# A change to a kernel

A Trainium2 kernel in Tile. Each change is traced through the code before it is run; then its result is given, and at the end why.

## The inputs

From the reference program:

~~~python
D_MODEL = 1024
BATCH = 1
SEQ = 1024
DEPTH = 2
N_MIXERS = 2
CONV_WIDTH = 31
HGRN_HEADS = 8
HGRN_DK = D_MODEL // HGRN_HEADS
HGRN_DV = D_MODEL // HGRN_HEADS
FORGET_DIM = HGRN_HEADS * HGRN_DK
CHUNK = 64
D_FF = 4 * D_MODEL
N_CONV_LAYERS = (DEPTH + 1) // 2
N_HGRN_LAYERS = DEPTH // 2
EPS = 1e-6
kernel_name = "hybrid_conformer_hgrn2_adaln_encoder"
_drawn_inputs = setup_inputs
def setup_inputs(seed: int = 0) -> dict:
    key = jax.random.key(seed)
    ks = jax.random.split(key, 20)
    f32 = jnp.float32
    D = D_MODEL
    def nrm(k, shape, scale):
        return jax.random.normal(k, shape, f32) * scale
    return {
        "x": nrm(ks[0], (BATCH, SEQ, D), 1.0),
        "c": nrm(ks[1], (BATCH, D), 1.0),
        "norm1_g": 1.0 + nrm(ks[2], (DEPTH, D), 0.05),
        "norm2_g": 1.0 + nrm(ks[3], (DEPTH, D), 0.05),
        "ada_w": nrm(ks[4], (DEPTH, D, 6 * D), 0.5 * D ** -0.5),
        "ada_b": nrm(ks[5], (DEPTH, 6 * D), 0.01),
        "mlp_w1": nrm(ks[6], (DEPTH, D, D_FF), D ** -0.5),
        "mlp_w2": nrm(ks[7], (DEPTH, D_FF, D), D_FF ** -0.5),
        "conv_w_in": nrm(ks[8], (N_CONV_LAYERS, D, 2 * D), D ** -0.5),
        "conv_dw_w": nrm(ks[9], (N_CONV_LAYERS, CONV_WIDTH, D), CONV_WIDTH ** -0.5),
        "conv_dw_b": nrm(ks[10], (N_CONV_LAYERS, D), 0.01),
        "conv_ln_g": 1.0 + nrm(ks[11], (N_CONV_LAYERS, D), 0.05),
        "conv_ln_b": nrm(ks[12], (N_CONV_LAYERS, D), 0.01),
        "conv_w_out": nrm(ks[13], (N_CONV_LAYERS, D, D), D ** -0.5),
        "hgrn_w_in": nrm(ks[14], (N_HGRN_LAYERS, D, 5 * D), D ** -0.5),
        "hgrn_lb_logits": nrm(ks[15], (DEPTH, FORGET_DIM), 0.5),
        "hgrn_gn_g": 1.0 + nrm(ks[16], (N_HGRN_LAYERS, D), 0.05),
        "hgrn_w_out": nrm(ks[17], (N_HGRN_LAYERS, D, D), D ** -0.5),
        "final_g": 1.0 + nrm(ks[18], (D,), 0.05),
    }
def setup_inputs(seed=0):
    import zlib
    import numpy as np
    out = dict(_drawn_inputs(seed))
    spreads = {}
    factors = {'norm1_g': 3.638,
     'conv_dw_b': 8.0,
     'conv_ln_g': 4.896,
     'conv_ln_b': 8.0,
     'hgrn_lb_logits': 6.935,
     'hgrn_gn_g': 6.413}
    for name, (base, spread) in spreads.items():
        noise = np.random.default_rng([zlib.crc32(name.encode()), seed]).standard_normal(out[name].shape)
        drawn = base * np.exp(spread * noise) if base else spread * noise
        out[name] = __import__('jax').numpy.asarray(drawn.astype(out[name].dtype))
    for name, factor in factors.items():
        out[name] = (out[name] * factor).astype(out[name].dtype)
    return out
~~~

## The kernel

This version passes the check below. Parts that the changes do not touch are left out, as marked.

~~~python
import itertools
import concourse.bass as bass
import numpy as np
from concourse import mybir
F32 = mybir.dt.float32
F32R = mybir.dt.float32r
U8 = mybir.dt.uint8
I32 = mybir.dt.int32
AF = mybir.ActivationFunctionType
ALU = mybir.AluOpType
P = 128
D = 1024
T = 1024
NB = D // P
H = 512
# ... lines 16 to 22 left out
LEVELS = [1, 2, 4, 8, 16, 32, 64]
GATES = [[], [0], [], [1], [], [2], [], [3], [4, 5, 6, 7]]
QUOTA = [5] + [17] * 7 + [5, 10, 10, 10, 10, 10, 13]
NORM = 3
VSPLIT = 72
AT = [(1, 0, 8), (2, 0, 5), (2, 0, 6)]
DN = 202
DV = 172
NWIN = 3
G = 256
NG = D // G
PASS = [range(0, 5), range(5, 8)]
KEPT = [3, 4]
# ... lines 36 to 49 stand in the diff
SN = [(2, 1), (2, 2), (2, 4)]
SQ = [(1, 1), (1, 2), (1, 4)]
KEEP = 3
QT = 256
AW = 8
PW = [("co", 3), ("co", 4)]
_VECS = [("c", 8), ("norm1_g", 16), ("norm2_g", 16), ("conv_dw_b", 8), ("conv_ln_g", 8), ("conv_ln_b", 8),
         ("hgrn_lb_logits", 16), ("hgrn_gn_g", 8), ("final_g", 8)]
VOFF = {}
_o = 0
# ... lines 60 to 63 left out
class K:
    def __init__(self, tc, ins, out):
        self.tc, self.nc, self.ins, self.out = tc, tc.nc, ins, out
        self.uid = self.ndg = 0
        self.pin = self.pins = False
        self.turn = {"acc": 0, "aux": 0}
        self.pq = self.kept = None
    def nm(self, s):
        self.uid += 1
        return f"{s}_{self.uid}"
    def t512(self, s="t"):
        return self.tp.tile([P, H], F32, tag="t", name=self.nm(s))
    def bank(self, tag):
# ... lines 77 to 83 left out
    def plan(self):
# ... lines 85 to 95 left out
        for ps in range(len(PASS)):
            for g in range(NG):
                for k in range(0, NB, 2):
                    L.append((("ci", ps, g, k // 2), [w_in[:, k + i, :, g * G:(g + 1) * G] for i in range(2)], "whole"))
        out("co", i["conv_w_out"][0])
        for l in range(2):
            if l == 1:
                hw = i["hgrn_w_in"][0]
                for h in range(NH + 1):
                    for part in (1, 2, 0):
                        if h < NH:
                            L.append((("hi", h, part), [col(hw, part * NB + h)], "std"))
                    for k in range(2 if h < NH and h % 2 == 0 else 0):
                        c = 3 * D + h * P
                        L.append((("hv", h, k), [rows(hw[k * H:(k + 1) * H, c:c + 2 * P])], "std"))
                    for g in GATES[h]:
                        L.append((("hi", g, 4), [col(hw, 4 * NB + g)], "std"))
                out("ho", i["hgrn_w_out"][0])
            w1 = i["mlp_w1"][l]
            for p in range(NPAIR):
                c = slice(2 * p * P, (2 * p + 2) * P)
                L.append((("w1", l, p), [rows(w1[k * KH * P:(k + 1) * KH * P, c]) for k in range(2)], "pair"))
        self.wlist = L
        self.windex = {e[0]: j for j, e in enumerate(L)}
        self.extra = {("co", b): ("sp", "a") for b in (3, 4)}
        self.wnext = self.fnext = 0
        self.raws = {}
        self.wready = {}
        self.wdram = {}
    def raw(self):
        return self.wp.tile([P, 1024], F32, tag="raw", name=self.nm("raw"), bufs=4)
    def fetch(self, upto):
        while self.fnext <= min(upto, len(self.wlist) - 1):
            key, aps, kind = self.wlist[self.fnext]
            self.raws[key] = []
            if kind == "whole":
                raw = self.raw()
                for i, ap in enumerate(aps):
                    self.nc.sync.dma_start(out=raw[:, self.hs(i)].rearrange("p (h n) -> p h n", h=2), in_=ap)
                self.raws[key].append(raw)
                self.fnext += 1
                continue
            for ap in aps:
                raw = self.raw()
                self.nc.sync.dma_start(out=raw.rearrange("p (k n) -> p k n", n=ap.shape[-1]), in_=ap)
                self.raws[key].append(raw)
            self.fnext += 1
    def prep(self, upto):
# ... lines 144 to 149 stand in the diff
                                "pair": self.prep_pair}[kind](key, aps, raws, kind)
            self.wnext += 1
    def wtiles(self, key):
        pool, tag = self.extra.get(key, ("wp", "w"))
        bufs = {} if key in self.extra else {"bufs": 6}
        return [getattr(self, pool).tile([P, 1024], F32R, tag=tag, name=self.nm(t), **bufs) for t in ("wh", "wl")]
    def prep_std(self, key, aps, raws, kind):
        nc = self.nc
        raw = raws[0]
        n = aps[0].shape[-1]
        wh, wl = self.wtiles(key)
        nc.scalar.copy(out=wh, in_=raw)
        eng = nc.gpsimd if key in PW else nc.vector
        eng.tensor_tensor(out=wl, in0=raw, in1=wh.bitcast(F32), op=ALU.subtract)
        if kind == "whole":
            return wh, wl
        if kind == "spill":
            self.wdram[key] = [self.dp.tile([P, 1024], F32, tag=t, name=t) for t in (self.nm("wd"), self.nm("wd"))]
            for d, w in zip(self.wdram[key], (wh, wl)):
                nc.sync.dma_start(out=d, in_=w.bitcast(F32))
        return [(wh[:, k * n:(k + 1) * n], wl[:, k * n:(k + 1) * n]) for k in range(1024 // n)]
    def prep_again(self, key, aps, raws, kind):
        w = self.wtiles(key)
# ... lines 173 to 204 stand in the diff
        return self.wready[key]
    def mm3(self, ps, w, cols, acts, among=None):
        n = len(acts)
        for k in range(n):
            hi, lo = acts[k][:, 0], acts[k][:, 1]
            wh, wl = (t[:, cols] for t in w[k])
            if among and k in among:
                among[k]()
            m = self.nc.tensor.matmul(ps, wh, hi, start=(k == 0), stop=False)
            if among and k in among:
                self.tc.keep_in_program_order(m)
            self.nc.tensor.matmul(ps, wh, lo, start=False, stop=False)
            self.nc.tensor.matmul(ps, wl, hi, start=False, stop=(k == n - 1))
    def mm3_paced(self, ps, w, acts, swap=False):
        n = len(acts)
        for k in range(n):
            hi, lo = acts[k] if swap else (acts[k][:, 0], acts[k][:, 1])
            wh, wl = w[k]
            for i, (a, b) in enumerate(((wh, hi), (wh, lo), (wl, hi))):
                m = self.nc.tensor.matmul(ps, a, b, start=(k == 0 and i == 0), stop=(k == n - 1 and i == 2))
                if self.pin or self.pins and k + i == 0:
# ... lines 226 to 228 left out
    def split(self, dst, src, eng=None):
        self.nc.scalar.copy(out=dst[:, 0], in_=src)
        return (eng or self.nc.vector).tensor_tensor(out=dst[:, 1], in0=src, in1=dst[:, 0].bitcast(F32),
                                                     op=ALU.subtract)
    def setup(self):
# ... lines 234 to 247 left out
        self.AB = cp.tile([P, 2, 2, NB], F32, name="AB")
        self.cond = cp.tile([P, NB], F32, name="cond")
# ... lines 250 to 252 left out
    def V(self, name, layer=0):
        o = VOFF[name] + layer * NB
        return self.vec[:, o:o + NB]
    def setup_late(self):
        nc, sp = self.nc, self.sp
# ... lines 258 to 262 left out
        raw = None
        for i in range(n + 2):
            if i % 4 == 0:
                raw = self.raw()
                w = min(4, n + 2 - i) * G
                nc.sync.dma_start(out=raw[:, 0:w], in_=self.ins["dft"][:, i * G:i * G + w])
            src = raw[:, i % 4 * G:i % 4 * G + (G if i < n else DV)]
            hi, lo = (self.F[i][:, e].rearrange("p c f -> p (c f)") if i < n else self.Gm[:, e, i - n] for e in range(2))
            nc.scalar.copy(out=hi, in_=src)
            nc.vector.tensor_tensor(out=lo, in0=src, in1=hi.bitcast(F32), op=ALU.subtract)
        self.W = sp.tile([P, 2, D], F32, name="W")
# ... lines 274 to 281 left out
    def load_masks(self):
        nc = self.nc
        self.masks = self.sp.tile([P, len(LEVELS), P], U8, name="masks", bufs=1)
        st = self.raw()[:, 0:len(LEVELS) * P]
        nc.sync.dma_start(out=st, in_=self.ins["masks"])
        nc.scalar.copy(out=self.masks.rearrange("p l t -> p (l t)"), in_=st)
# ... lines 288 to 304 left out
    def ada_tile(self, bufs):
        if bufs == "raw":
            return self.raw()
        if bufs:
            return self.sp.tile([P, D], F32, tag="aw", name=self.nm("aw"), bufs=bufs)
        return self.hp.tile([P, D], F32, tag="h", name=self.nm("aw"))
    def cond_rows(self, bufs):
        nc = self.nc
        out = self.sp.tile([P, D], F32, tag="cond", name=self.nm("cond"), bufs=1) if bufs else self.ada_tile(bufs)
        if self.kept is not None:
            nc.sync.dma_start(out=out, in_=self.kept.broadcast_to([P, D]))
            return out
        self.kept = self.dp.tile([1, D], F32, name="kept")
        for s in range(2):
            c, v = (self.t512(t)[0:1] for t in ("c", "silu"))
            nc.sync.dma_start(out=c, in_=self.ins["c"][:, self.hs(s)])
            nc.scalar.activation(out=v, in_=c, func=AF.Sigmoid)
            nc.vector.tensor_tensor(out=v, in0=c, in1=v, op=ALU.mult)
            ps = self.acc()
            nc.tensor.matmul(ps, self.ones_m[0:1], v, start=True, stop=True)
# ... lines 325 to 336 stand in the diff
                                                   accum_out=m)
                if layer == 0 and part == 1:
                    self.tc.keep_in_program_order(i)
            else:
                nc.gpsimd.tensor_tensor(out=raw, in0=raw, in1=cond, op=ALU.mult)
                if late:
                    yield
                i = nc.scalar.activation(out=raw, in_=raw, func=AF.Copy, accum_out=m)
                if late:
                    self.tc.keep_in_program_order(i)
            if eng == "vector" or layer == part // 2 == 0:
                self.ada_done(layer, part, m, b, 1)
            elif b == NB - 1:
                self.ada_done(layer, part, self.mod[:, layer, part], 0, NB, nc.gpsimd)
            if not late:
                yield
    def ada_pe(self, layer, part):
        nc = self.nc
        ps = [self.acc() for _ in range(2)]
        for k in range(NB):
            raw = self.ada_tile(0)
            nc.sync.dma_start(out=raw, in_=self.ins["ada_w"][k * P:(k + 1) * P, :])
            for j in range(2):
                m = nc.tensor.matmul(ps[j][0:1], self.cond[:, k:k + 1], raw[:, self.hs(j)],
                                     start=(k == 0), stop=(k == NB - 1))
                self.tc.keep_in_program_order(m)
# ... lines 363 to 371 left out
    def ada_done(self, layer, part, src, b, n, eng=None):
# ... lines 373 to 375 left out
        eng = eng or nc.vector
        eng.tensor_tensor(out=m, in0=src, in1=self.adab[:, o:o + n], op=ALU.add)
        if part in (1, 4):
# ... lines 379 to 385 left out
    def adas(self, items, bufs):
        cond = self.cond_rows(bufs)
        for layer, part in items:
# ... lines 389 to 397 left out
        for _ in range(3):
# ... lines 399 to 401 left out
    def newton(self, ps, n=4):
# ... lines 403 to 407 left out
    def spread(self, r, bank=None, pin=False):
# ... lines 409 to 419 left out
    def token_sums(self, ps, sq, pin=False):
# ... lines 421 to 425 left out
    def sumsq(self, srcs, npool=0, late=False):
# ... lines 427 to 429 left out
        for i in sorted(range(len(srcs)), key=lambda i: (i % n, i)):
# ... lines 431 to 435 left out
            eng, acc = (nc.vector, a) if i < n else (nc.gpsimd, pa)
# ... lines 437 to 445 left out
    def hs(self, s):
        return s if isinstance(s, slice) else slice(s * H, (s + 1) * H)
    def stages(self, srcs, npool=0, ps=None, bank=None, pool=None):
        st = {}
        acc = None
        n = srcs[0].shape[-1]
        for i, x in enumerate(srcs):
# ... lines 453 to 455 left out
            if i:
                eng = self.nc.gpsimd if i < npool else self.nc.vector
# ... lines 458 to 460 left out
        def sums():
# ... lines 462 to 466 left out
    def norm_among(self, layer, s, B, at):
        sums, spread, st = self.stages(self.xs(s)[::-1] if s else self.xs(s))
# ... lines 469 to 486 left out
    def norm_mod(self, layer, n, s, r):
        ts, res = [], []
        for b in range(NB + 2):
# ... lines 490 to 494 left out
            if b >= 2:
                h, i = self.mod_split(layer, n, b - 2, ts[b - 2])
                self.tc.keep_in_program_order(i)
                res.append(h)
        return res
    def pieces(self, pool, tag, bufs):
        t = [pool.tile([P, 2, H], F32, tag=tag, name=self.nm("ts"), bufs=bufs) for _ in range(KH // 2)]
        return [t[k // 2][:, k % 2] for k in range(KH)]
    def two(self):
        return self.sp.tile([P, 2, H], F32, tag="c", name=self.nm("c"), bufs=CB)
    def mlp_norm(self, layer, s, r, B):
        nc, sp = self.nc, self.sp
        pin = self.tc.keep_in_program_order
        shift = self.mod[:, layer, 3]
        sh1, sh2 = ([shift[:, j * KH + k:j * KH + k + 1] for k in range(KH)] for j in range(2))
        def scale(j, dst):
            for k in range(KH):
                b = j * KH + k
                i = nc.vector.scalar_tensor_tensor(out=dst[k], in0=self.x[b][:, self.hs(s)],
                                                   scalar=self.AB[:, layer, 1, b:b + 1], in1=r,
                                                   op0=ALU.mult, op1=ALU.mult)
# ... lines 516 to 563 stand in the diff
            if s:
                self.tc.keep_in_program_order(i)
    def start(self):
        nc = self.nc
        cond = self.cond_rows(AW)
        for s in range(2):
            self.load_x(s)
        scale = self.ada(0, 1, cond, lambda: self.ada_tile(AW), "vector")
        ps = self.aux()
        for s in range(2):
            sums, _, _ = self.stages(self.xs(s), ps=ps[:, 4 * s:], pool=self.sp)
            sums()
        r = self.newton(ps, 8)
        rs = [self.spread(r[:, 4 * s:4 * s + 4], pin=True) for s in range(2)]
        for _ in scale:
            pass
        self.ada_pe(0, 0)
        h = [[self.hp.tile([P, 2, H], F32R, tag="h", name=self.nm("h")) for _ in range(NB)] for _ in range(2)]
        def scale(b, s, c):
            t = self.t512("h")[:, c]
            nc.vector.scalar_tensor_tensor(out=t, in0=self.x[b][:, self.hs(s)][:, c], scalar=self.AB[:, 0, 0, b:b + 1],
                                           in1=rs[s][:, c], op0=ALU.mult, op1=ALU.mult)
            return b, s, c, t
        def split(b, s, c, t):
            bias = self.gcol(0, 0, b)
            hi, lo = (h[s][b][:, e, c] for e in range(2))
            nc.scalar.activation(out=hi, in_=t, func=AF.Identity, bias=bias)
            nc.vector.scalar_tensor_tensor(out=lo, in0=t, scalar=bias, in1=hi.bitcast(F32),
                                           op0=ALU.add, op1=ALU.subtract)
        first = (PASS[0].stop - 4) * P
# ... lines 594 to 605 left out
    def residual(self, ps, layer, part, b, s):
        x = self.x[b][:, self.hs(s)]
        self.nc.vector.scalar_tensor_tensor(out=x, in0=ps, scalar=self.gcol(layer, part, b), in1=x,
                                            op0=ALU.mult, op1=ALU.add)
    def conv_in(self, ps, g, h, U):
        nc = self.nc
        banks = {t: self.acc() if i < 3 else self.mbank() for i, t in enumerate(PASS[ps])}
        for kp in range(NB // 2):
            wh, wl = self.weights(("ci", ps, g, kp))
            for k in range(2 * kp, 2 * kp + 2):
                a, b = (w[:, self.hs(k % 2)] for w in (wh, wl))
                for t, bank in banks.items():
                    c = slice(t % 4 * P, (t % 4 + 1) * P)
                    hi, lo = (h[t // 4][k][:, e, c] for e in range(2))
                    nc.tensor.matmul(bank, hi, a, start=(k == 0), stop=False)
                    nc.tensor.matmul(bank, hi, b, start=False, stop=False)
                    nc.tensor.matmul(bank, lo, a, start=False, stop=(k == NB - 1))
            if kp < NB // 2 - 1:
                yield
        for t, bank in banks.items():
            w = self.t512("u")
            nc.scalar.activation(out=w[:, 0:G], in_=bank[:, G:], func=AF.Sigmoid)
            nc.vector.tensor_tensor(out=w[:, G:], in0=bank[:, 0:G], in1=w[:, 0:G], op=ALU.mult)
            if t in KEPT:
                u = self.ukept[g * len(KEPT) + KEPT.index(t)]
            else:
                u = self.sp.tile([P, 2, G], F32R, tag="u", name=self.nm("u"), bufs=4)
            nc.scalar.copy(out=u[:, 0], in_=w[:, G:])
            nc.vector.tensor_tensor(out=u[:, 1], in0=w[:, G:], in1=u[:, 0].bitcast(F32), op=ALU.subtract)
            U[g, t] = u
        yield
    def mbank(self):
        return self.mu.tile([P, H], F32, tag="mu", name=self.nm("mu"))
    def forward(self, s, g, U):
        nc = self.nc
        Y = []
        for j in range(NWIN):
            ps = self.aux()
            ts = [(i, 4 * s + t) for i, (w, t) in enumerate(SHIFTS) if w == j and 0 <= 4 * s + t < NB]
            for c in range(2):
                out = ps[:, c * G:(c + 1) * G]
                for n, (i, t) in enumerate(ts):
                    fh, fl = (self.F[i][:, e, c] for e in range(2))
                    hi, lo = (U[g, t][:, e] for e in range(2))
                    nc.tensor.matmul(out, fh, hi, start=(n == 0), stop=False)
                    nc.tensor.matmul(out, fh, lo, start=False, stop=False)
# ... lines 652 to 663 left out
    def backward(self, s, g, Y, ys, sums):
# ... lines 665 to 673 left out
        for b in range(G // P):
            y = self.yp.tile([P, H], F32, tag="y", name=self.nm("y"))
            n = g * G // P + b
            bias = self.V("conv_dw_b")[:, n:n + 1]
            nc.scalar.activation(out=y, in_=banks[b], func=AF.Identity, bias=bias)
            if n == 1:
                sums.append(self.qp.tile([P, H], F32, tag="sq", name=self.nm("ysum")))
# ... lines 681 to 683 left out
    def conv_norm(self, ys, sums, s, z):
# ... lines 685 to 688 left out
        m = self.t512("mu")
        nc.scalar.copy(out=m, in_=mu)
        a = [None, None]
        for b in sorted(range(NB), key=lambda b: (b % len(CPOOL), b in CPOOL)):
            y = ys[b]
            pool = b in CPOOL
            eng = nc.gpsimd if pool else nc.vector
            eng.tensor_tensor(out=y, in0=y, in1=m if pool else mu, op=ALU.subtract)
            sq = (self.t512("sq") if a[pool] or pool else self.qp.tile([P, H], F32, tag="sq", name=self.nm("sq")))
            nc.scalar.activation(out=sq, in_=y, func=AF.Square)
            if a[pool] is None:
                a[pool] = sq
            else:
                eng.tensor_tensor(out=a[pool], in0=a[pool], in1=sq, op=ALU.add)
            if b % 3 == 0:
                yield
        nc.vector.tensor_tensor(out=a[0], in0=a[0], in1=a[1], op=ALU.add)
        ps = self.mbank()
        self.token_sums(ps, a[0])
        yield
        r = self.spread(self.newton(ps), self.mbank)
        yield
        ts = []
        pin = self.tc.keep_in_program_order if s else lambda i: None
        def scale(b):
            i = nc.vector.scalar_tensor_tensor(out=ys[b], in0=ys[b], scalar=self.V("conv_ln_g")[:, b:b + 1], in1=r,
                                               op0=ALU.mult, op1=ALU.mult)
            if b:
                pin(i)
            t = self.t512("sg")
            nc.scalar.activation(out=t, in_=ys[b], func=AF.Sigmoid, bias=self.V("conv_ln_b")[:, b:b + 1])
            ts.append(t)
        def swish(b):
            pin(nc.vector.scalar_tensor_tensor(out=ts[b], in0=ys[b], scalar=self.V("conv_ln_b")[:, b:b + 1], in1=ts[b],
                                               op0=ALU.add, op1=ALU.mult))
        def split(b):
            z.append(self.hp.tile([P, 2, H], F32R, tag="h", name=self.nm("z")))
            i = self.split(z[b], ts[b], nc.gpsimd if b % 2 else None)
            if not b % 2:
                pin(i)
        for b in range(NB + 2):
            for n, f in enumerate((scale, swish, split)):
                if 0 <= b - n < NB:
                    f(b - n)
            yield
    def conv_layer(self, h):
        nc, tc = self.nc, self.tc
        z = [[], []]
        with tc.tile_pool(name="y", bufs=2 * NB) as self.yp:
            Y, S, U = [[], []], [[], []], {}
            norm = iter(())
            with tc.tile_pool(name="conv", bufs=1) as self.sp:
# ... lines 741 to 754 stand in the diff
                        go()
                        if prev:
                            F = self.forward(*prev, U)
                        go()
                        go()
                        if prev:
                            self.backward(*prev, F, Y[prev[0]], S[prev[0]])
                            if prev == (0, NG - 1):
                                norm = self.conv_norm(Y[0], S[0], 0, z[0])
                        go()
                        prev = (ps, g)
                F = self.forward(*prev, U)
                self.x = [self.xp.tile([P, T], F32, tag="x", name=self.nm("x")) for _ in range(NB)]
                for s in range(2):
                    self.load_x(s)
                for _ in norm:
                    pass
                self.backward(*prev, F, Y[1], S[1])
            with tc.tile_pool(name="convout", bufs=6) as self.sp:
                norm = self.conv_norm(Y[1], S[1], 1, z[1])
                with tc.high_priority():
                    for _ in range(6):
                        next(norm)
                def step():
                    for _ in range(2):
                        with tc.high_priority():
                            next(norm, None)
# ... lines 782 to 788 stand in the diff
            b = NB - 1 - n if s else n
            w = self.weights((key, b, "again") if s and n >= KEEP else (key, b), 0 if s and n < KEEP else 3)
            ps = self.acc()
            self.mm3(ps, w, slice(0, P), z[s], among.get((n,)))
            self.residual(ps, layer, 2, b, s)
            step()
    def hidden(self, layer, B, step=lambda: None, among={}):
        nc = self.nc
        A = {i: [self.dp.tile([P, T], F32, tag=t, name=t) for t in (self.nm("hid") for _ in range(NT))]
             for i in ORDER2}
        st = {}
        def evict(ps):
            e = self.t512("e")
            nc.scalar.copy(out=e, in_=ps)
            return e
        def put(ps, e, c):
            nc.vector.tensor_tensor(out=c, in0=ps, in1=e, op=ALU.add)
            nc.vector.scalar_tensor_tensor(out=c, in0=c, scalar=0.0, in1=c, op0=ALU.max, op1=ALU.mult)
            return c
        def store(p, i, c):
            nc.sync.dma_start(out=A[i][p // 2][:, self.hs(p % 2)], in_=c)
        def sub(a, b, out=None):
# ... lines 811 to 864 stand in the diff
        return A
    def output(self, layer, A, mid, step=lambda n: None):
        nc = self.nc
        w2 = self.ins["mlp_w2"][layer].rearrange("(t e k p) n -> t k p e n", p=P, k=2, e=2)
        seq = [(i, t) for i in ORDER2 for t in range(NT)]
        last = layer == 1
        NL = len(seq) - (NT if last else 0)
        R, R1 = {}, {}
        raws, sums, ops = {}, {}, {}
        a3 = lambda x: x.rearrange("p (e n) -> p e n", e=2)
        def wload(t, o, k, dst, pin=True):
            i = nc.sync.dma_start(out=a3(dst), in_=w2[t, k][:, :, o * H:(o + 1) * H])
            if pin:
                self.tc.keep_in_program_order(i)
            return dst
        def hold():
            return self.hp.tile([P, T], F32, tag="h", name=self.nm("hold"))
        def aload(i, t, early):
            a = self.raw() if early else self.two().rearrange("p e n -> p (e n)")
            nc.sync.dma_start(out=a, in_=A[i][t])
            return a
        def load(i, t, early=False):
            if i == 1:
                R1[t] = wload(t, 0, 0, hold(), t >= READY)
            elif i == 5:
                R[t] = wload(t, 1, 0, hold())
            raw = {5: (1, 1), 3: (0, 1), 7: (1, 0), 2: (0, 1), 4: (1, 1)}.get(i)
            raws[i, t] = aload(i, t, early), raw and wload(t, *raw, self.raw())
        def add(i, t):
            act, raw = raws.pop((i, t))
            out, a, b, op = {1: (R1.get(t), None, None, None), 5: (R.get(t), R.get(t), raw, ALU.add),
                             6: (R.get(t), R.get(t), R1.get(t), ALU.subtract),
                             3: (R.get(t), raw, R.get(t), ALU.subtract),
                             7: (R1.get(t), R1.get(t), raw, ALU.subtract)}.get(i, (raw, None, None, None))
            if op is not None:
                nc.gpsimd.tensor_tensor(out=out, in0=a, in1=b, op=op)
            sums[i, t] = act, out
        def split2(src, pl, tag, bufs):
            hi, lo = (pl.tile([P, T], F32R, tag=tag, name=self.nm("o"), **bufs) for _ in range(2))
# ... lines 904 to 906 left out
        def split(i, t):
            act, w = sums.pop((i, t))
            ops[i, t] = split2(w, self.wp, "w", {"bufs": 6}), split2(act, self.sp, "hx", {"bufs": 12})
        def products(ps, w, act, k, first, stop, n=H):
            (wh, wl), (hi, lo) = w, act
            for j in range(4):
                c = slice(k * H + j * P, k * H + (j + 1) * P)
                m = nc.tensor.matmul(ps[j], wh[:, c], hi, start=first, stop=False, skip_group_check=True)
                if self.pin:
                    self.tc.keep_in_program_order(m)
                    self.pin = False
                nc.tensor.matmul(ps[j], wh[:, c], lo, start=False, stop=False, skip_group_check=True)
                nc.tensor.matmul(ps[j], wl[:, c], hi, start=False, stop=stop, skip_group_check=True)
# ... lines 920 to 960 left out
        i, W, fs = 4, {}, []
        for q in range(2):
            cols = slice(H + q * QT, H + (q + 1) * QT)
            ps = [(self.aux if q else self.acc)()[:, 0:QT] for _ in range(4)]
            for t in range(NT):
# ... lines 966 to 973 left out
                a = self.sp.tile([P, 2, 2, QT], F32R, tag="hx", name=self.nm("o"), bufs=12)
                src = a3(act)[:, :, q * QT:(q + 1) * QT]
# ... lines 976 to 981 left out
    def hgrn_in(self, hd, h, out, among={}):
        nc = self.nc
        sp = self.sp
# ... lines 985 to 995 left out
        F = [sp.tile([P, T], F32, tag="e4", name=self.nm("F"), bufs=3) for _ in range(2)]
        KK = [sp.tile([P, T], F32, tag="k4", name=self.nm("K"), bufs=5) for _ in range(2)]
# ... lines 998 to 1045 left out
    def scan(self, hd, e):
        nc, sp = self.nc, self.sp
        F, KK, QQ, q, ks, V = (e[n] for n in ("F", "KK", "QQ", "q", "ks", "V"))
        V = V[hd % 2]
# ... lines 1050 to 1058 left out
        A, B = KK
        dec = [(F[0], 0), (F[1], 0)]
        for li, c in enumerate(LEVELS):
# ... lines 1062 to 1089 left out
            A = N
# ... lines 1091 to 1106 left out
            else:
                src = lambda j: self.view(dec[0][0], dec[0][1] + j, [[2 * nb, 2], [2, nb]])
# ... lines 1109 to 1192 left out
    def gate(self, hd, h):
        nc = self.nc
        w = self.weights(("hi", hd, 4))
        for s in range(2):
# ... lines 1197 to 1200 left out
            first = (hd, s) not in self.begun
# ... lines 1202 to 1216 left out
        for i, _ in enumerate(scan):
# ... lines 1218 to 1220 left out
    def hgrn_layer(self, h):
# ... lines 1222 to 1225 left out
        gen = self.adas([(1, 2), (1, 4), (1, 3), (1, 5)], "raw")
        V, vals = {}, iter(())
        for hd in range(NH + 1):
            e = {}
            if hd < NH:
                self.M.append(self.xp.tile([P, T], F32, tag="x", name=self.nm("m")))
# ... lines 1232 to 1268 left out
    def finish(self, s, r=None, npool=NB):
        nc = self.nc
        if r is None:
            sums, spread, st = self.stages(self.xs(s))
# ... lines 1273 to 1293 left out
                tc.tile_pool(name="hp", bufs=2 * NB) as self.hp, tc.tile_pool(name="wp", bufs=3) as self.wp, \
# ... lines 1295 to 1312 left out
    def rest(self, z):
        tc, nc = self.tc, self.nc
        B = {}
        with tc.tile_pool(name="mlp0", bufs=1) as self.sp:
            self.lower_bounds()
            gen = self.adas([(0, 5)], "raw")
            self.out_proj("co", z, 0, 1, among=self.norm_among(0, 0, B, OA))
            A = self.hidden(0, B, lambda: next(gen, None), self.norm_among(0, 1, B, OB))
            gen = self.adas([(1, 1), (1, 0)], "raw")
# ... lines 1322 to 1335 left out
    def part2(self, h2):
# ... lines 1337 to 1347 left out
        B = {}
        with tc.tile_pool(name="mlp1", bufs=1) as self.sp:
            self.out_proj("ho", z, 1, 0)
            self.out_proj("ho", z, 1, 1, among=self.norm_among(1, 0, B, OA))
            A = self.hidden(1, B, among=self.norm_among(1, 1, B, OB))
# ... lines 1353 to 1368 left out
    on = f <= DN // 2
    def dft(n, ok, scale=1.0):
# ... lines 1371 to 1392 left out
    aps = {n: nc.dram_tensor(f"in_{n}", a.shape, mybir.dt.from_np(a.dtype), kind="ExternalInput").ap()
           for n, a in arrays.items()}
# ... lines 1395 to 1399 left out
~~~

## The check

Each version is built for the chip and then run in the instruction-level simulator with its race detector on. The run must end, and the outputs must be finite and agree with the reference within bounds. A version can fail by a data race, a semaphore race, a deadlock, NaN or inf, wrong values, a read of memory that it has not written, or a refusal by the build. The simulator fills memory that was never written with NaN and refuses most reads of bytes that still belong to an earlier tile. Tile gives a tile its slot at its first write; tiles of one tag take their slots in the order in which the code first writes them, while other ready work may be reordered; a deadlock over slots is found when the kernel is built.

## Change 1, to the kernel above

~~~diff
--- before.py
+++ after.py
@@ -36,14 +36,15 @@
 SHIFTS = [(j, t) for j in range(NWIN) for t in range(-1, 5)
           if any(0 <= P * t + p - DV * j + PAD < DV + KW - 1 for p in range(P))]
 CPOOL = (5, 6, 7)
-OA = [(0, 4), (1, 2), (1, 3)]
-OB = [(0, 1, 3), (1, 1, 2), (1, 1, 3)]
+OA = [(0, 4), (2, 0), (2, 1)]
+OB = [(0, 1, 3), (1, 2, 0), (1, 2, 1)]
 NPAIR = FF // P // 2
 KH = NB // 2
 ORDER = [1, 2, 5, 6, 3, 7, 4]
 CB = 3
 READY = 4
 EARLY = 2
+EORDER = [5, 3, 6, 7, 4]
 ORDER2 = [1, 5, 6, 3, 7, 2, 4]
 NT = NPAIR // 2
 OUTS = {1: [(0, 1)], 5: [(1, 0)], 6: [(0, 0)], 3: [(0, 0)], 7: [(1, 0), (1, 1)], 2: [(0, 1)], 4: [(1, 1)]}
@@ -144,6 +145,9 @@
         while self.wnext <= min(upto, len(self.wlist) - 1):
             self.fetch(self.wnext)
             key, aps, kind = self.wlist[self.wnext]
+            if kind == "pair" and key[2] == 0:
+                self.prep_early(key[1])
+                continue
             raws = self.raws.pop(key)
             self.wready[key] = {"std": self.prep_std, "spill": self.prep_std, "again": self.prep_again,
                                 "whole": self.prep_std,
@@ -173,32 +177,47 @@
         for t, d in zip(w, self.wdram[key[:2]]):
             self.nc.sync.dma_start(out=t.bitcast(F32), in_=d)
         return [tuple(t[:, k * P:(k + 1) * P] for t in w) for k in range(NB)]
-    def prep_pair(self, key, aps, raws, kind):
+    def pair(self, raws):
         nc = self.nc
         r1, r2 = (r.rearrange("p (k n) -> p k n", n=2 * P) for r in raws)
         a11, a21, a12, a22 = (r[:, :, j * P:(j + 1) * P] for r in (r1, r2) for j in range(2))
         s1 = self.t512("s1").rearrange("p (k n) -> p k n", n=P)
         ops = {}
-        def split(i, a):
+        src = {1: a11, 2: a12, 5: s1, 6: a11, 3: a12, 7: a21, 4: a22}
+        sums = [(s1, a21, a22, ALU.add), (a21, a11, a21, ALU.subtract), (a11, s1, a11, ALU.subtract),
+                (a12, a12, a11, ALU.subtract)]
+        need = {1: 0, 2: 0, 5: 2, 6: 3}
+        def run(i):
+            while 4 - len(sums) < need.get(i, 4):
+                out, a, b, op = sums.pop(0)
+                nc.gpsimd.tensor_tensor(out=out, in0=a, in1=b, op=op)
             w = self.wp.tile([P, 2, KH * P], F32R, tag="w", name=self.nm("wp"), bufs=6)
             hi, lo = (w[:, j].rearrange("p (k n) -> p k n", n=P) for j in range(2))
-            nc.scalar.copy(out=hi, in_=a)
-            nc.vector.tensor_tensor(out=lo, in0=a, in1=hi.bitcast(F32), op=ALU.subtract)
+            nc.scalar.copy(out=hi, in_=src[i])
+            nc.vector.tensor_tensor(out=lo, in0=src[i], in1=hi.bitcast(F32), op=ALU.subtract)
             ops[i] = w
-        def add(out, a, b, op=ALU.subtract):
-            nc.gpsimd.tensor_tensor(out=out, in0=a, in1=b, op=op)
-        split(1, a11)
-        split(2, a12)
-        add(s1, a21, a22, ALU.add)
-        add(a21, a11, a21)
-        split(5, s1)
-        add(a11, s1, a11)
-        split(6, a11)
-        add(a12, a12, a11)
-        split(3, a12)
-        split(7, a21)
-        split(4, a22)
+        return ops, run
+    def prep_pair(self, key, aps, raws, kind):
+        ops, run = self.pair(raws)
+        for i in ORDER:
+            run(i)
         return ops
+    def prep_early(self, layer):
+        self.fetch(self.wnext + EARLY - 1)
+        pairs = []
+        for p in range(EARLY):
+            key = ("w1", layer, p)
+            pairs.append(self.pair(self.raws.pop(key)))
+            self.wready[key] = pairs[p][0]
+        self.wnext += EARLY
+        self.early = [(p, i) for p in range(EARLY) for i in ORDER[:2]] + [(p, i) for i in EORDER for p in range(EARLY)]
+        self.pairs = pairs
+        self.prep_next(2 * EARLY)
+    def prep_next(self, n=1):
+        for _ in range(n):
+            if self.early:
+                p, i = self.early.pop(0)
+                self.pairs[p][1](i)
     def weights(self, key, ahead=2):
         if ahead:
             self.prep(self.windex[key] + ahead)
@@ -325,12 +344,21 @@
             nc.scalar.copy(out=out[:, self.hs(s)], in_=ps)
         nc.sync.dma_start(out=self.kept, in_=out[0:1])
         return out
-    def ada(self, layer, part, cond, tile, eng="vector", late=False):
-        nc = self.nc
-        for b in range(NB):
+    def ada(self, layer, part, cond, tile, eng="vector", late=False, ahead=0):
+        nc = self.nc
+        def load(b):
             raw = tile()
             o = (layer * 6 + part) * NB + b
             nc.sync.dma_start(out=raw, in_=self.ins["ada_t"][o * P:(o + 1) * P, :])
+            return raw
+        raws = []
+        for b in range(NB):
+            if ahead and b == 0:
+                raws.append(load(0))
+                yield
+            if b + ahead < NB:
+                raws.append(load(b + ahead))
+            raw = raws.pop(0)
             m = self.mod[:, layer, part, b:b + 1]
             if eng == "vector":
                 i = nc.vector.scalar_tensor_tensor(out=raw, in0=raw, scalar=1.0, in1=cond, op0=ALU.mult, op1=ALU.mult,
@@ -516,48 +544,67 @@
                 if b:
                     pin(i)
             return dst
-        def split(src, shifts, pool, tag, bufs=None):
+        def split(src, shifts):
             res = []
-            more = {"bufs": bufs} if bufs else {}
             for k in range(KH):
-                h = pool.tile([P, 2, H], F32R, tag=tag, name=self.nm("h"), **more)
-                hi = h[:, 0].bitcast(F32)
-                if shifts is None:
-                    nc.scalar.copy(out=h[:, 0], in_=src[k])
-                    i = nc.vector.tensor_tensor(out=h[:, 1], in0=src[k], in1=hi, op=ALU.subtract)
-                else:
-                    nc.scalar.activation(out=h[:, 0], in_=src[k], func=AF.Identity, bias=shifts[k])
-                    i = nc.vector.scalar_tensor_tensor(out=h[:, 1], in0=src[k], scalar=shifts[k], in1=hi,
-                                                       op0=ALU.add, op1=ALU.subtract)
-                pin(i)
+                h = self.hp.tile([P, 2, H], F32R, tag="h", name=self.nm("h"))
+                nc.scalar.activation(out=h[:, 0], in_=src[k], func=AF.Identity, bias=shifts[k])
+                pin(nc.vector.scalar_tensor_tensor(out=h[:, 1], in0=src[k], scalar=shifts[k],
+                                                   in1=h[:, 0].bitcast(F32), op0=ALU.add, op1=ALU.subtract))
                 res.append(h)
             return res
         if s == 0:
             t21 = [t[:, j] for t in (self.two() for _ in range(KH // 2)) for j in range(2)]
             self.t11 = scale(0, self.pieces(sp, "hx", 12))
-            B[1] = split(self.t11, sh1, self.hp, "h")
+            B[1] = split(self.t11, sh1)
             self.t21 = scale(1, t21)
-            B[2] = split(self.t21, sh2, self.hp, "h")
+            B[2] = split(self.t21, sh2)
             return
         d = self.rp.tile([P, KH], F32, tag="dsh", name=self.nm("dsh"), bufs=1)
         nc.vector.tensor_tensor(out=d, in0=shift[:, KH:], in1=shift[:, 0:KH], op=ALU.subtract)
         t11, t21 = self.t11, self.t21
-        def sub(out, a, b, eng=nc.vector):
+        t12, t22 = (self.pieces(sp, "hx", 12) for _ in range(2))
+        def scale1(dst, j):
+            def f(k):
+                b = j * KH + k
+                pin(nc.vector.scalar_tensor_tensor(out=dst[k], in0=self.x[b][:, self.hs(s)],
+                                                   scalar=self.AB[:, layer, 1, b:b + 1], in1=r,
+                                                   op0=ALU.mult, op1=ALU.mult))
+            return f
+        def sub(out, a, b):
+            return lambda k: pin(nc.vector.tensor_tensor(out=out[k], in0=a[k], in1=b[k], op=ALU.subtract))
+        dsh = [d[:, k:k + 1] for k in range(KH)]
+        todo = [(5, (scale1(t12, 0), sub(t11, t12, t11)), t11, None, "h"),
+                (3, (scale1(t22, 1),), t22, sh2, "hx"),
+                (6, (sub(t11, t22, t11),), t11, sh2, "h"),
+                (7, (sub(t12, t22, t12),), t12, dsh, "hx"),
+                (4, (sub(t21, t21, t11),), t21, None, "hx")]
+        late = []
+        def low():
+            src, h, sh = late.pop(0)
+            hi = h[:, 0].bitcast(F32)
+            if sh is None:
+                pin(nc.vector.tensor_tensor(out=h[:, 1], in0=src, in1=hi, op=ALU.subtract))
+            else:
+                pin(nc.vector.scalar_tensor_tensor(out=h[:, 1], in0=src, scalar=sh, in1=hi,
+                                                   op0=ALU.add, op1=ALU.subtract))
+        for i, make, src, sh, tag in todo:
+            B[i] = []
             for k in range(KH):
-                i = eng.tensor_tensor(out=out[k], in0=a[k], in1=b[k], op=ALU.subtract)
-                if eng is nc.vector:
-                    pin(i)
-        t12 = scale(0, self.pieces(sp, "hx", 12))
-        sub(t11, t12, t11)
-        B[5] = split(t11, None, self.hp, "h")
-        t22 = scale(1, self.pieces(sp, "hx", 12))
-        sub(t11, t22, t11)
-        B[6] = split(t11, sh2, self.hp, "h")
-        sub(t12, t22, t12, nc.gpsimd)
-        B[3] = split(t22, sh2, sp, "hx", 12)
-        sub(t21, t21, t11, nc.gpsimd)
-        B[7] = split(t12, [d[:, k:k + 1] for k in range(KH)], sp, "hx", 12)
-        B[4] = split(t21, None, sp, "hx", 12)
+                for f in make:
+                    f(k)
+                pool, bufs = (self.hp, {}) if tag == "h" else (sp, {"bufs": 12})
+                h = pool.tile([P, 2, H], F32R, tag=tag, name=self.nm("h"), **bufs)
+                if sh is None:
+                    nc.scalar.copy(out=h[:, 0], in_=src[k])
+                else:
+                    nc.scalar.activation(out=h[:, 0], in_=src[k], func=AF.Identity, bias=sh[k])
+                B[i].append(h)
+                late.append((src[k], h, sh and sh[k]))
+                if len(late) > (1 if i == 5 else 2):
+                    low()
+        while late:
+            low()
     def load_x(self, s):
         for b in range(NB):
             i = self.nc.sync.dma_start(out=self.x[b][:, self.hs(s)], in_=self.ins["x"][b * P:(b + 1) * P, self.hs(s)])
@@ -741,14 +788,14 @@
                 self.setup_late()
                 cond = self.sp.tile([P, D], F32, name="condc")
                 nc.sync.dma_start(out=cond, in_=self.kept.broadcast_to([P, D]))
-                gen = itertools.chain(*(self.ada(0, part, cond, self.raw, "vector") for part in (2, 4, 3)))
+                gen = itertools.chain(*(self.ada(0, part, cond, self.raw, "vector", ahead=1) for part in (2, 4, 3)))
                 prev = None
                 for ps in range(2):
                     for g in range(NG):
                         ci = self.conv_in(ps, g, h, U)
                         def go():
                             next(ci)
-                            for _ in range(1 if ps or g else 0):
+                            for _ in range((0, 2, 2, 2, 1, 0, 0, 0)[ps * NG + g]):
                                 next(gen, None)
                             for _ in range(ps):
                                 next(norm, None)
@@ -782,7 +829,8 @@
                 self.out_proj("co", z, 0, 0, step=step)
                 for _ in norm:
                     pass
-        assert next(gen, None) is None
+        for _ in gen:
+            raise AssertionError
         return z
     def out_proj(self, key, z, layer, s, step=lambda: None, among={}):
         for n in range(NB):
@@ -811,54 +859,77 @@
             out = self.qp.tile([P, H], F32, tag="sq", name=self.nm("t")) if out is None else out
             nc.gpsimd.tensor_tensor(out=out, in0=a, in1=b, op=ALU.subtract)
             return out
-        def product(p, i):
-            W = self.weights(("w1", layer, p), 1 if p < NPAIR - 1 else 0)
-            d = st.setdefault(p, {})
+        def begin(p, i):
+            d = st.setdefault(p, {"done": set()})
+            if p < EARLY:
+                self.prep_next()
+                if (p, i) == (1, EORDER[3]):
+                    self.fetch(self.windex["w1", layer, EARLY])
+                ahead = (p, i) == (0, EORDER[4])
+                d["w", i] = self.weights(("w1", layer, p), EARLY if ahead else 0)[i]
+            else:
+                d["w", i] = self.weights(("w1", layer, p), 1 if p < NPAIR - 1 else 0)[i]
             if i in (1, 5):
                 d["bank", i] = self.acc()
             elif i in (2, 4):
                 d["bank", i] = self.aux()
+        def products(p, i, k):
+            d = st[p]
             ps = d["bank", {6: 1, 7: 1, 3: 5}.get(i, i)]
-            f = among.get((p, i), {})
-            for k in range(KH):
-                wh, wl = (W[i][:, j, k * P:(k + 1) * P] for j in range(2))
+            wh, wl = (d["w", i][:, j, k * P:(k + 1) * P] for j in range(2))
+            hi, lo = B[i][k][:, 0], B[i][k][:, 1]
+            f = among.get((p, i), {}).get(k)
+            if f:
+                f()
                 hi, lo = B[i][k][:, 0], B[i][k][:, 1]
-                if k in f:
-                    f[k]()
-                m = nc.tensor.matmul(ps, wh, hi, start=(k == 0 and i not in (3, 6, 7)), stop=False,
-                                     skip_group_check=True)
-                if k in f:
-                    self.tc.keep_in_program_order(m)
-                nc.tensor.matmul(ps, wh, lo, start=False, stop=False, skip_group_check=True)
-                nc.tensor.matmul(ps, wl, hi, start=False, stop=(k == KH - 1), skip_group_check=True)
+            m = nc.tensor.matmul(ps, wh, hi, start=(k == 0 and i not in (3, 6, 7)), stop=False,
+                                 skip_group_check=True)
+            if f:
+                self.tc.keep_in_program_order(m)
+            nc.tensor.matmul(ps, wh, lo, start=False, stop=False, skip_group_check=True)
+            nc.tensor.matmul(ps, wl, hi, start=False, stop=(k == KH - 1), skip_group_check=True)
+        def end(p, i):
+            d = st[p]
+            done = d["done"]
+            done.add(i)
             if i in (1, 5, 6, 7):
-                d["e", i] = evict(ps)
+                d["e", i] = evict(d["bank", {6: 1, 7: 1}.get(i, i)])
             if i == 2:
                 d["c"] = self.two()
-                d["b12"] = put(ps, d["e", 1], d["c"][:, 0])
-            elif i == 3:
-                d["b11"] = put(ps, d["e", 6], d["c"][:, 1])
+                d["b12"] = put(d["bank", 2], d["e", 1], d["c"][:, 0])
+            elif i in (3, 6) and {3, 6} <= done:
+                d["b11"] = put(d["bank", 5], d["e", 6], d["c"][:, 1])
                 store(p, 1, d["b11"])
                 d["t1"] = sub(d["b12"], d["b11"])
                 store(p, 5, d["t1"])
             elif i == 7:
                 d["c"] = self.two()
-                d["b21"] = put(ps, d["e", 5], d["c"][:, 0])
+                d["b21"] = put(d["bank", 1], d["e", 5], d["c"][:, 0])
                 store(p, 2, d["b21"])
             elif i == 4:
-                b22 = put(ps, d["e", 7], d["c"][:, 1])
+                b22 = put(d["bank", 4], d["e", 7], d["c"][:, 1])
                 store(p, 3, b22)
                 t2 = sub(b22, d["t1"])
                 store(p, 6, t2)
                 store(p, 4, sub(d["b21"], t2))
                 store(p, 7, sub(b22, d["b12"], d["b12"]))
                 step()
+        def product(p, i):
+            begin(p, i)
+            for k in range(KH):
+                products(p, i, k)
+            end(p, i)
         for p in range(EARLY):
             for i in ORDER[:2]:
                 product(p, i)
-        for i in ORDER[2:]:
+        for i in EORDER:
             for p in range(EARLY):
-                product(p, i)
+                begin(p, i)
+            for k in range(KH):
+                for p in range(EARLY):
+                    products(p, i, k)
+            for p in range(EARLY):
+                end(p, i)
         for p in range(EARLY, NPAIR):
             for i in ORDER:
                 product(p, i)
~~~

### Trace

1. Hunks in order.
- OA and OB move the norm pieces to (2,0),(2,1) of `out_proj` and (1,2,0),(1,2,1) of `hidden`; `EORDER` is new.
- `prep` gets a branch for pair 0 of a layer.
- `prep_pair` is cut into `pair`/`run`, with `prep_early` and `prep_next` (tags "w" 6, "raw" 4, "t").
- `ada` gets `ahead` (tag "raw").
- `mlp_norm` for s=1 goes per k with delayed lows (tags "hx" 12, "h" 16, "c" 3).
- `conv_layer` gets new counts of `next(gen)` and a new exhaustion test.
- `hidden` gets `begin`/`products`/`end`, with the early pairs interleaved by k (PSUM acc/aux, "c", "t", "sq").

2. OA/OB. The `out_proj` lookup is `among.get((n,))` and the `hidden` lookup is `among.get((p, i), {}).get(k)`. Tuples (2,0),(2,1) and (1,2,0),(1,2,1) have the same form as the old ones. B[1] and B[2] are ready at n=2 of `out_proj`, before `hidden`. At (1,2,1) `mlp_norm` writes B[5], and the first use of B[5] is `EORDER`'s first entry, later in code. `products` reads B[2] before and after `f()`, and B[2] exists. Closed.

3. The sums in `pair`. `need` is {5: 2, 6: 3}, 0 for 1 and 2, else 4; `4 - len(sums)` counts the sums done.
- For `EORDER`: run(5) does s1 = a21+a22 and a21 = a11-a21. run(3) then does a11 = s1-a11 and a12 = a12-a11. run(6), 7 and 4 read a11, a21 and a22.
- Are a11 and a12 overwritten before splits 1 and 2 read them? Those are the first four entries of `early`, emitted earlier.
- For `ORDER`: 5 → two sums, 6 → a third, 3 → the fourth.

The values are the old ones. The sums are GpSimd ops on SBUF, which is legal.

4. `mlp_norm`, tag "hx" with 12 slots.
- t11 2, t12 2, t22 2 and B[3] 4 make 10. B[7][0] and B[7][1] make 12.
- B[7][2] can take t22's first tile, whose last read is `sub(t12, t22, t12)` at k=1. B[7][3] takes the second after the sub at k=3.
- B[4][0] takes t12's first tile, since the lows of B[7][0] and B[7][1] are out (`late` keeps 2).
- B[4][1] takes t11's first tile after the t21 sub at k=1. B[4][2] takes t12's second tile after low B[7][3]. B[4][3] takes t11's second tile after the sub at k=3.

No wait points forward in code. In-place overwrites: the last low on the i=5 values of t11 (k=3) is popped at i=3, k=1, before i=6 rewrites t11. Values hold.

5. Tag "c", `CB = 3`. t21 holds two slots and p0's first tile the third. p1's first tile is asked for in `end(1, 2)`, after the `mlp_norm` code that releases t21. At i=7 p1 asks for a fourth live tile, which waits for one of p0's. That one is freed by the i=4 work of p0, which needs no new "c" tile and whose put is not pinned. This closes on dependencies.

6. Accumulation over interleaved products. Bank 1 takes 1, 6, 7 and bank 5 takes 5, 3 and then, with `{3, 6} <= done`, gives b11. `start=(k == 0 and i not in (3, 6, 7))` clears only at 1, 5, 2, 4. p0 and p1 use separate banks, so no `first_mm` clears another group's bits, as the Trainium skill's PSUM page warns. e5 is taken before 3 is added to bank 5. e6 is bank 1 after 6, e7 after 7. Right.

7. `ada` with `ahead=1` adds one yield per part: 3 × 9 = 27 yields. With four `go()` per step, though, counts (0,2,2,2,1,0,0,0) give 4 × 7 = 28 calls of `next`. The 28th call ends the chain, so `for _ in gen` finds nothing. Closed.

8. Who calls `prep_early`, and what does `prep` do after it? `prep` runs `while self.wnext <= min(upto, ...)`. At the pair-0 entry it calls `self.prep_early(key[1])`, which does `self.wnext += EARLY` and emits only `prep_next(2 * EARLY)`, that is (0,1),(0,2),(1,1),(1,2). Then `continue`. Nothing stops the loop from going on to pair 2 while ten early splits are still pending.

9. The caller is `out_proj`: `self.weights((key, b, "again") if s and n >= KEEP else (key, b), 0 if s and n < KEEP else 3)`. For s=1, n=3..7 uses the again keys b=4..0. In `plan`, `out("co", ...)` is followed directly by the `w1` entries of l=0. Call L the index of the last again entry, used at n=7 if the list follows use. Then L+1, L+2, L+3 are ("w1",0,0), ("w1",0,1), ("w1",0,2).
- n=5: upto = L-2+3 = L+1, so `prep_early`; wnext = L+3.
- n=6: upto = L+2, nothing.
- n=7: upto = L+3, so wnext = L+3 passes the test and `fetch` plus `prep_pair` of ("w1",0,2) are emitted.

The body of `out` is left out. Whatever the order of its again entries, the key of the last one is used with ahead 3, unless unused entries follow it.

10. What does pair 2 ask for at that point? Its two raws come from tag "raw", `bufs=4`, all held by the raws of pairs 0 and 1. Pair 0's raws free only after run(4) of pair 0, which a later `begin` emits. Its seven "w" tiles come in code after (0,1),(0,2),(1,1),(1,2) and before (0,5), and tiles of one tag are first written in code order. So pair 0's w tile for i=5 waits for pair 2's tiles. Those wait for pair 2's raw DMA, which waits for pair 0's raws, which wait for splits 5..4 of pair 0. That is a cycle.

11. Would the "w" tag alone get past it? Six slots: the four early tiles free after products 1 and 2. Pair 2's 1, 2, 5, 6, 3, 7 then fill all six, and its seventh, 4, waits for a pair 2 product to release one. Pair 2's bank comes after the early pairs' i=5 acc banks in code, and those products need the w tiles still queued behind. Stuck as well.

12. Did the old code survive the same look-ahead? There pairs 0 and 1 were emitted whole before pair 2, so raw and w orders only pointed backward. The new `begin` calls `weights(..., EARLY if ahead else 0)` at (0,4) to bring in pair 2, which matches the intended place, but `out_proj` gets there first. Layer 1 behaves alike after `out("ho", ...)`.

13. Weighing: arithmetic, PSUM groups, "hx", "c" and the generator counts close. The remaining finding is a slot cycle over "raw" and "w", present on every schedule and met when the kernel is built. The one reservation is the omitted body of `out`. Forecast: a deadlock.

Verdict before the run: it deadlocks (chance of passing: 17 in 100).

### Result

The version deadlocked.

~~~text
DeadlockException: Deadlock detected!
Tile raw_615_3610 (needed by I-3611, InstDMACopy from kernel.py::141) is waiting for a slot of tag 'raw' of pool 'wp' (bufs=4); all of that tag's slots are held by raw_603_3536, raw_604_3538, raw_605_3540, raw_606_3542.
Tile cond_1152_6613 (needed by I-6614, InstDMACopy from kernel.py::334) is waiting for a slot of tag 'cond' of pool 'mlp0' (bufs=1); all of that tag's slots are held by cond_753_4130.
If the tiles on a line above must be live at the same time, raise bufs= for their tag or give some of them another tag.
  line 1467, in kernel: with _tile.TileContext(nc, schedule_with_timeline_sim=True) as tc:
~~~

## Trying a fix

Steps 8 to 10 found it: `raw_615` is pair 2's first raw, requested at n=7 of `out_proj`, and `raw_603` to `raw_606` belong to pairs 0 and 1. `prep` must stop while `self.early` holds splits, which covers both layers and every caller; the `cond` line is likely a consequence.

~~~diff
--- before.py
+++ after.py
@@ -121,4 +121,5 @@
         self.extra = {("co", b): ("sp", "a") for b in (3, 4)}
         self.wnext = self.fnext = 0
+        self.early = []
         self.raws = {}
         self.wready = {}
@@ -143,5 +144,5 @@
             self.fnext += 1
     def prep(self, upto):
-        while self.wnext <= min(upto, len(self.wlist) - 1):
+        while self.wnext <= min(upto, len(self.wlist) - 1) and not self.early:
             self.fetch(self.wnext)
             key, aps, kind = self.wlist[self.wnext]
~~~

After `prep_early` ten splits remain, and ten `begin` calls drain them by (1,6). So (1,7) fetches pair 2 and (0,4) prepares it with `self.early` empty. Each early "w" tile then waits only for a product emitted before it. The remaining risk is a second cycle over "t", "sq" or the PSUM tags, whose counts are left out, or a wrong release order in `mlp_norm`; the printed orders give no sign of either. Chance of passing: 77 in 100.

The patched version passed the check.

The run confirms that this order of preparation builds and passes, though not on a chip. The patch cures the fault for the check. It gives up only the look-ahead to pair 2 from `out_proj`. "Each early "w" tile waits only for a product emitted before it" is false: the first four likely wait for the tiles of n=5 and n=6, whose products come after `prep_early`, but need none of the early tiles.

## Why change 1 failed

The rule is the one given under "The check": tiles of one tag are first written in the order in which the code writes them, and a tag has a fixed number of slots. A later group may therefore be emitted ahead only when the work that frees its slots needs no tile whose first write has to come after the group's own. That work itself may stand later in the code. In the passing kernel `prep_pair` emitted every split of pairs 0 and 1 before pair 2, so the same look-ahead was harmless.

On a chip. The build stops while the instructions are being ordered, so no program exists and nothing reaches a chip.

The trace in hindsight. The forecast was right, by the real cause, and steps 8 to 10 decided it. Two statements are false. The first is in step 10, "Pair 0's raws free only after run(4) of pair 0". The first raw holds a11 and a21, last read by run(6) and run(7), so it frees after run(7); only the second, with a12 and a22, waits for run(4). Both splits were still pending, so the cycle stands. The second is in step 12, that in the old code "raw and w orders only pointed backward". The old `prep_pair` emitted seven "w" tiles for pair 0 over six slots before any product of that pair, so the seventh waits for a pair 0 product that stands later in the code. The old order closed because that product needs no tile queued behind the seventh. Step 9 rested on the left-out body of `out`, and step 2's claim that `mlp_norm` runs at (1,2,1) rests on left-out lines of `norm_among`. The deadlocked build could not test the closings in steps 4 to 6; the pass of the patched version agrees with them, but tests none of them alone.

To carry over. When a change postpones part of a tile group's preparation, check every look-ahead call, including those in other functions, for one that emits the next group first while the postponed part still holds the slots of a shared tag.
